# A change to a kernel

A Trainium2 kernel in Tile. Each change is traced through the code before it is run; then its result is given, and at the end why.

## The inputs

From the reference program:

~~~python
D_MODEL = 1024
BATCH = 1
SEQ = 1024
DEPTH = 2
CTX_LEN = 256
GRID_W = 64
BLOCK = 128
WINDOW = 128
ROPE_BASE = 10000.0
NORM_EPS = 1e-6
NEG_INF = -1e30
F32 = jnp.float32
MIX_W = D_MODEL
RW_HEAD = 64
RW_W = MIX_W // 4
RW_HEADS = RW_W // RW_HEAD
RW_DECAY_LORA = 32
RW_ICLR_LORA = 32
RW_GATE_LORA = 64
RW_GN_EPS = 64e-5
DF_W = MIX_W // 4
DF_HEADS = 4
DF_V = DF_W // DF_HEADS
DF_QK = DF_V // 2
GQ_W = MIX_W - RW_W - DF_W
GQ_HEAD = 64
GQ_HEADS = GQ_W // GQ_HEAD
GQ_KV = 2
GQ_GROUP = GQ_HEADS // GQ_KV
D_FF = ((8 * D_MODEL // 3 + 127) // 128) * 128
IN_SIZES = (RW_W, RW_W, RW_W, RW_GATE_LORA, 2 * RW_DECAY_LORA, 2 * RW_ICLR_LORA,
            DF_HEADS * 2 * DF_QK, DF_HEADS * 2 * DF_QK, DF_W,
            GQ_HEADS * GQ_HEAD, GQ_KV * GQ_HEAD, GQ_KV * GQ_HEAD)
IN_W = sum(IN_SIZES)
kernel_name = 'hybrid_rwkv7_diffattn_swa_prefix_dit'
_first_inputs = setup_inputs
_narrow_inputs = setup_inputs
~~~

The reference program's inputs, by name, type and shape:

~~~text
x: float32 [1, 1024, 1024]
c: float32 [1, 1024]
ctx: float32 [1, 256, 1024]
c_ctx: float32 [1024]
ada_w: float32 [2, 1024, 6144]
ada_b: float32 [2, 6144]
norm_g: float32 [2, 4, 1024]
w_in: float32 [2, 1024, 2496]
w_out: float32 [2, 1024, 1024]
rw_conv: float32 [2, 3, 768]
rw_w0: float32 [2, 2, 256]
rw_w_up: float32 [2, 2, 32, 256]
rw_a0: float32 [2, 2, 256]
rw_a_up: float32 [2, 2, 32, 256]
rw_g_up: float32 [2, 64, 256]
rw_k_k: float32 [2, 256]
rw_k_a: float32 [2, 256]
rw_r_k: float32 [2, 4, 64]
rw_ln_g: float32 [2, 256]
rw_ln_b: float32 [2, 256]
df_lambda: float32 [2, 4, 32]
df_norm_g: float32 [2, 64]
gq_sink: float32 [2, 8]
ff_w_gate: float32 [2, 1024, 2816]
ff_w_up: float32 [2, 1024, 2816]
ff_w_down: float32 [2, 2816, 1024]
ff_conv_w: float32 [2, 3, 2816]
ff_conv_b: float32 [2, 2816]
~~~

## The kernel

This version passes the check below. Parts that the changes do not touch are left out, as marked.

~~~python
import itertools
import math
from contextlib import ExitStack
import numpy as np
import concourse.bass as bass
import concourse.tile as tile
from concourse import mybir
from concourse._compat import with_exitstack
F32 = mybir.dt.float32
F32R = mybir.dt.float32r
BF16 = mybir.dt.bfloat16
I32 = mybir.dt.int32
AF = mybir.ActivationFunctionType
ALU = mybir.AluOpType
AX = mybir.AxisListType
PSUM = bass.MemoryType.PSUM
# ... lines 17 to 29 left out
DEPTH = 2
IB = 1
QR = 'sync'
QA = 'sync'
QN = 'sync'
QI = 'gpsimd'
SA = (6, 4)
SB = (7, 7)
LAG = 2
VT = ((), (1,3))
YB = 2
QB = 1
PKB = 12
SHARE = 1.0
# ... lines 44 to 50 stand in the diff
ABF = 8
NLO = "vp"
QF = "sync"
OPX = (1, 3, 5, 7)
# ... lines 55 to 61 stand in the diff
OPB = 1, 3, 3
ED = "p"
EX = "v"
EY = "v"
EZ = "p"
ES = "p"
EM = "v"
E1 = "p"
E2 = "v"
E3 = "p"
E4 = "v"
HB = 2
MRB = "od"
UFB = "ds"
ODB = 1
XB = 2
RRB = 2
PCP = ()
GRAM = 2
ADB = 0
# ... lines 82 to 91 stand in the diff
RB = 3
UB = 2
DF_HEADS = 4
DF_SCALE = 32 ** -0.5
LN2 = math.log(2.0)
GQ_SCALE = 64 ** -0.5
def host_consts():
    f = np.float32
    out = {}
    out["k_ident"] = np.eye(128, dtype=f)
    s = np.arange(64)
    strict = (s[:, None] < s[None, :]).astype(f)
# ... lines 104 to 114 left out
    same = (t[:, None] // 64) == (t[None, :] // 64)
# ... lines 116 to 124 left out
    sg = np.ones((128, 1), f)
# ... lines 126 to 130 left out
    out["k_band"] = band.reshape(128, 384)
# ... lines 132 to 135 left out
    tok = np.arange(1024)
    pos = np.stack([tok // 64, tok % 64], -1).astype(f)
    for nm, dim in (("df", 32), ("gq", 64)):
# ... lines 139 to 144 left out
        out[f"k_rope_{nm}"] = np.ascontiguousarray(
# ... lines 146 to 148 left out
class K:
    def __init__(self, ctx, tc, a, out, stop=None):
# ... lines 151 to 153 left out
        self.cp = ec(tc.tile_pool(name="const", bufs=1))
# ... lines 155 to 159 left out
    def nm(self, p):
        self.uid += 1
        return f"{p}{self.uid}"
    def sbuf(self, name, tags=(), side="left"):
        es = ExitStack()
        p = es.enter_context(self.tc.tile_pool(name=name, bufs=1, reuse_waits="tile", side=side))
        for t in tags:
            self.pools[t] = p
            es.callback(self.pools.pop, t)
        if not tags:
            self.mp = p
        return es
    def psum(self, name, banks, side="left"):
        es = ExitStack()
        self.pp = p = es.enter_context(self.tc.tile_pool(name=name, bufs=1, space=PSUM, reuse_waits="tile", side=side))
        for n, (t, k) in banks.items():
            self.banks[n] = (p, t, k)
            es.callback(self.banks.pop, n, None)
        return es
    def al(self, tag, shape, bufs=1, dt=F32, n=None):
        return self.pools.get(tag, self.mp).tile(shape, dt, tag=tag, bufs=bufs, name=self.nm(n or tag))
    def sm(self, shape, tag, bufs=2, dt=F32):
        return self.sp.tile(shape, dt, tag=tag, bufs=bufs, name=self.nm(tag))
    def bk(self, n):
        pool, tag, bufs = self.banks[n if n in self.banks else None]
        return pool.tile([128, 512], F32, tag=tag, bufs=bufs, name=self.nm(n))
    def dram(self, shape, n):
        return self.dp.tile(shape, F32, name=n, tag=n)
    def load(self, out, in_, q=None):
        (q or self.nc.sync).dma_start(out=out, in_=in_)
    def rsqrt(self, y, ss, scale, eps, n, op1=ALU.add, tag="n"):
# ... lines 191 to 195 left out
        v.tensor_scalar(out=t, in0=ss, scalar1=scale, scalar2=eps, op0=ALU.mult, op1=op1)
# ... lines 197 to 199 left out
        for _ in range(3):
# ... lines 201 to 209 left out
    def split(self, hi, lo, src, eh, el):
        nc = self.nc
        if eh == "a":
            nc.scalar.activation(hi, src, AF.Copy)
        elif eh == "v":
            nc.vector.tensor_copy(hi, src)
        else:
            nc.gpsimd.tensor_copy(hi, src)
        e = nc.vector if el == "v" else nc.gpsimd
        e.tensor_tensor(out=lo, in0=src, in1=hi, op=ALU.subtract)
    def mm3(self, out, lh, ll, rh, rl, first, last):
        mm = self.nc.tensor.matmul
        mm(out, lh, rh, start=first, stop=False)
        mm(out, lh, rl, start=False, stop=False)
        mm(out, ll, rh, start=False, stop=last)
    def consts(self):
        nc, a = self.nc, self.a
        self.ident = self.cp.tile([128, 128], F32, name="ident", tag="ident")
# ... lines 228 to 233 left out
        self.scr_gk = self.dram([2, 192, T], "scr_gk")
# ... lines 235 to 244 left out
        nc.scalar.activation(t, r, AF.Tanh, scale=0.5)
# ... lines 246 to 248 left out
        nc.tensor.transpose(ps[:, :16], t, self.ident[:16, :16])
        self.sT = self.cp.tile([128, 8, 2], F32, name="sT", tag="sT")
        nc.vector.tensor_copy(self.sT.rearrange("p k s -> p s k"), ps[:, :16].rearrange("p (s k) -> p s k", s=2))
    def ada(self, l, chunks, bufs):
        nc, a = self.nc, self.a
        for j in chunks:
            ps = self.bk("ada")
            c = slice(j * 256, j * 256 + 256)
# ... lines 257 to 271 left out
            for q in range(4):
                r = slice(32 * q, 32 * q + 2)
# ... lines 274 to 279 left out
    def ada_first(self):
        nc, a = self.nc, self.a
        rows = self.al("xj", [128, 128], 1, n="brow")[:24]
# ... lines 283 to 285 left out
        nc.tensor.transpose(pt[:, :24], rows, self.ident[:24, :24])
# ... lines 287 to 289 left out
        for j in range(4):
# ... lines 291 to 297 left out
            nc.scalar.activation(m, ps[0:2], AF.Copy)
            for k in range(4):
                c = 4 * j + k
                nc.tensor.transpose(pt[:, 2 * c:2 * c + 2], m[:, 128 * k:128 * k + 128], self.ident[:2, :2])
        m = self.sm([128, 40], "modm", 2)
        mv = m[:, 0:32].rearrange("p (s i k) -> p s i k", s=2, i=2)
        nc.vector.tensor_tensor(out=m[:, 0:32].rearrange("p (s j) -> p s j", s=2), in0=pt[:, :32].rearrange("p (j s) -> p s j", s=2),
                                in1=b[:, 0:16].unsqueeze(1).broadcast_to([128, 2, 16]), op=ALU.add)
        A = self.sm([128, 2, 8], "modA", 2)
        nc.vector.scalar_tensor_tensor(out=A, in0=mv[:, :, 1], scalar=1.0, in1=b[:, 16:24].unsqueeze(1).broadcast_to([128, 2, 8]),
                                       op0=ALU.add, op1=ALU.mult)
        return A, mv[:, :, 0]
    def modT(self, l, part):
# ... lines 311 to 317 left out
        nc.tensor.transpose(ps[:, :40], r, self.ident[:40, :40])
        m = self.sm([128, 40], "modm", 2)
        nc.vector.tensor_copy(m, ps[:, :40])
        A = self.sm([128, 2, 8], "modA", 2)
        mv = m[:, 0:32].rearrange("p (s i k) -> p s i k", s=2, i=2)
        nc.vector.scalar_tensor_tensor(
            out=A, in0=mv[:, :, 1], scalar=1.0, in1=m[:, 32:40].unsqueeze(1).broadcast_to([128, 2, 8]),
            op0=ALU.add, op1=ALU.mult)
        return A, mv[:, :, 0]
    def params(self, l):
# ... lines 328 to 337 left out
        nc.tensor.transpose(ps[:, :116], r, self.ident[:116, :116])
# ... lines 339 to 364 left out
        for t in self.Rb:
            nc.gpsimd.memset(t, 0.0)
        self.lnp = c("lnp", [128, 2, 256])
        self.load(self.lnp[:, 0], a["rw_ln_g"][l].partition_broadcast(128))
        self.load(self.lnp[:, 1], a["rw_ln_b"][l].partition_broadcast(128))
        self.gup = c("gup", [64, 256])
        self.load(self.gup, a["rw_g_up"][l])
    def at_params(self, l):
        nc, a = self.nc, self.a
        self.dng = self.sm([128, 64], "dng", 1)
        self.load(self.dng, a["df_norm_g"][l].partition_broadcast(128))
# ... lines 376 to 382 stand in the diff
        nc.vector.tensor_tensor(out=lp, in0=lv[:, 0:4:2], in1=lv[:, 1:4:2], op=ALU.mult)
        ls = self.sm([128, 4], "ls", 1)
        nc.vector.tensor_reduce(out=ls[:, 0:2], in_=lp, axis=AX.X, op=ALU.add)
        nc.scalar.activation(ls[:, 0:2], ls[:, 0:2], AF.Exp)
        li = 0.8 - 0.6 * math.exp(-0.3 * l)
        nc.vector.tensor_tensor(out=ls[:, 2:3], in0=ls[:, 1:2], in1=ls[:, 0:1], op=ALU.subtract)
        nc.vector.tensor_scalar(out=ls[:, 3:4], in0=ls[:, 2:3], scalar1=-li, scalar2=None, op0=ALU.add)
        self.nlam = ls[:, 3:4]
        nc.vector.tensor_scalar(out=self.dng, in0=self.dng, scalar1=1.0 - li, scalar2=None, op0=ALU.mult)
    def mask(self, tag, r):
        m = self.al(tag, [128, 4])
# ... lines 394 to 402 stand in the diff
            if t < NCTX:
                return self.a["ctx"][0, t * 128:(t + 1) * 128, :]
            return self.a["x"][0, (t - NCTX) * 128:(t - NCTX + 1) * 128, :]
        return self.scr_x[i][t * 128:(t + 1) * 128, :]
    def norm_hT(self, *args, **kw):
        K.together(self.norm_steps(*args, **kw))
    def norm_rows(self, src, tiles):
        nc = self.nc
        n = len(tiles)
        ss = self.sm([128, 4], "nss", 2)
        rs = self.sm([128, 4], "nrs", 2)
        xs = []
        for i, t in enumerate(tiles):
            x = self.al("x", [128, D], self.xb)
            self.load(x, self.xsrc(src, t))
            if self.rs is None:
                j = self.al("xj", [128, D], 1, BF16)
                nc.scalar.activation(j, x, AF.Square, accum_out=ss[:, i:i + 1])
            xs.append(x)
# ... lines 422 to 428 left out
    def norm_steps(self, src, tiles, A, SH, dst, one=None, hb=HB):
# ... lines 430 to 434 left out
        for k in range(KD):
            ps = self.bk("hTp")
            for i in range(n):
                nc.tensor.transpose(ps[:, i * 128:(i + 1) * 128], xs[i][:, k * 128:(k + 1) * 128], self.ident)
            p = ps[:, :w] if one is None else ps[:, one:one + 1]
            h = self.al("h", [128, 384], hb)[:, :w if one is None else 1]
            nc.scalar.activation(h, p, AF.Identity, scale=A[:, s, k:k + 1], bias=SH[:, s, k:k + 1])
            hi, lo = dst(k)
            self.split(hi, lo, h, "v", NLO[k % 2])
            yield
    GROUPS = (((2, 3, 4), (0, 1)), ((5, 6, 7), (8, 9)))
    def load_hT(self, *args):
        h = []
        K.together(self.load_steps(h, *args))
        return h
    def load_steps(self, h, src, g, half, A, SH):
        tiles = self.GROUPS[g][half]
        n = 128 * len(tiles)
        w = n
        h += [self.al("hB" if half else f"hA{g}", [128, 2, w], 8, F32R) for _ in range(KD)]
        yield from self.norm_steps(src, tiles, A, SH, lambda k: (h[k][:, 0], h[k][:, 1]))
    def wchunk(self, l, cols):
# ... lines 457 to 459 left out
        K.together(self.wsteps(out, l, cols, w2))
        return out
    def wsteps(self, out, l, cols, slots):
        for k in range(KD):
# ... lines 464 to 468 left out
            self.split(hi[:, :w], lo[:, :w], r[:, :w], "a", "v" if k % 2 else "p")
            out.append((hi, lo))
            yield
    def fm_proj(self, W, o, m, evac, g, halves):
        for i in halves:
# ... lines 474 to 478 left out
            evac(ps[:m, :n], slice(t0, t0 + n))
    def rw_proj(self, W, o, j, g, halves):
        def evac(ps, tok):
            st = self.al("stg", [128, 384], 4)[:, :tok.stop - tok.start]
            self.nc.scalar.activation(st, ps, AF.Copy)
            self.load(self.scr_raw[j][:, tok], st)
        self.fm_proj(W, o, 128, evac, g, halves)
    def rw_lora(self, W, o_gd, o_wd, g, halves):
        nc = self.nc
        def egd(ps, tok):
            st = self.al("stg", [128, 384], 4)[:64, :tok.stop - tok.start]
            nc.scalar.activation(st, ps, AF.Tanh, scale=0.5)
            nc.gpsimd.tensor_scalar(out=st, in0=st, scalar1=1.0, scalar2=0.5, op0=ALU.add, op1=ALU.mult)
            self.load(self.scr_sg[:, tok], st)
        def ewa(ps, tok):
            st = self.al("stg", [128, 384], 4)[:, :tok.stop - tok.start]
            nc.scalar.activation(st[0:64], ps[0:64], AF.Tanh)
            nc.vector.tensor_copy(st[64:128], ps[64:128])
            self.load(self.scr_wa[:, tok], st)
        self.fm_proj(W, o_wd, 128, ewa, g, (1, 0))
        self.fm_proj(W, o_gd, 64, egd, g, halves)
    def tm_proj(self, W, i, j, w):
        ps = self.bk("tm")
        c = slice(j * 128, j * 128 + 128)
# ... lines 503 to 505 left out
    def rope(self, dst, ps, tab, g, dim):
# ... lines 507 to 511 left out
        nc.vector.tensor_tensor(out=t1[:, :w].rearrange("p (g d) -> p g d", g=g), in0=pv,
                                in1=tab[:, 0:dim].unsqueeze(1).broadcast_to([128, g, dim]), op=ALU.mult)
# ... lines 514 to 517 left out
        for h in range(2):
            nc.vector.tensor_tensor(out=o5[:, :, :, h], in0=p5[:, :, :, 1 - h],
                                    in1=s4[:, :, h].unsqueeze(1).broadcast_to([128, g, 2, hf]), op=ALU.mult)
        nc.gpsimd.tensor_tensor(out=dst, in0=t1[:, :w], in1=t2[:, :w], op=ALU.add)
    def parts(self, x, src, n, w, d, scale=1.0):
# ... lines 523 to 525 left out
        if scale != 1.0:
            nc.vector.tensor_scalar(out=sv, in0=sv, scalar1=scale, scalar2=None, op0=ALU.mult)
        nc.scalar.activation(xv[:, :, 0], sv, AF.Copy)
# ... lines 529 to 532 left out
        for i0 in range(0, n, 4):
# ... lines 534 to 544 left out
    def attn_proj(self, l, g, W0=None, done=None):
# ... lines 546 to 548 left out
        for base, cols in self.ATTN:
            W = W0 if W0 and base == 0 else self.wchunk(l, cols)
            for i, j, t in [(i, j, t) for i in range(2) for j, t in enumerate(self.GROUPS[g][i])]:
# ... lines 552 to 554 left out
                tok = slice(t * 128, t * 128 + 128)
# ... lines 556 to 600 left out
    def in_rwkv(self, l, g):
        last = l == DEPTH - 1
        hv = (0,) if last and g == 0 else (1, 0)
        W = self.wchunk(l, [(512, 448)])
# ... lines 605 to 607 left out
        W = self.wchunk(l, [(0, 512)])
# ... lines 609 to 627 left out
    def in_first(self, l, src, done):
        A, SH = self.mod
# ... lines 630 to 638 left out
        for _ in self.attn_proj(l, 0, self.W0, done):
# ... lines 640 to 672 left out
        two = lambda: [[[None] * 5 for _ in range(2)] for _ in range(2)]
# ... lines 674 to 677 left out
    def rw_prep(self, st, ct, pr, last, x=""):
        nc = self.nc
        v, wc = st["v"][ct], st["wc"]
        vv, gp, act, mm = nc.vector, nc.gpsimd, nc.scalar, nc.tensor.matmul
# ... lines 682 to 688 left out
        sl = slice(c0, c0 + 256)
# ... lines 690 to 695 left out
        act.activation(sq, k, AF.Square, scale=kkw)
# ... lines 697 to 705 left out
        vv.tensor_tensor(out=th, in0=pw.rearrange("p (i d c) -> p i d c", i=2, d=2),
                         in1=w0c.unsqueeze(1).broadcast_to([128, 2, 2, 128]), op=ALU.add)
        act.activation(th, th, AF.Tanh, scale=0.5)
        yield
        thh = tmp([128, 2, 2, 128], "thh", F32R)
        act.activation(thh, th, AF.Copy, bias=1.0)
        thl = tmp([128, 2, 2, 128], "thl", F32R)
        vv.scalar_tensor_tensor(out=thl, in0=th, scalar=1.0, in1=thh, op0=ALU.add, op1=ALU.subtract)
# ... lines 714 to 719 left out
        vv.scalar_tensor_tensor(out=kk, in0=k, scalar=kkw, in1=ps[:, :256], op0=ALU.mult, op1=ALU.mult)
# ... lines 721 to 723 left out
        for d in range(2):
            mm(pa[:, d * 256:d * 256 + 256], self.lora[64:128, d * 256 + ct * 128:d * 256 + ct * 128 + 128], wa[64:128],
               start=True, stop=True)
            act.activation(ta[:, d], pa[:, d * 256:d * 256 + 256], AF.Tanh, scale=0.5,
                           bias=ph[:, 2 * d + ct:2 * d + ct + 1])
        kb2 = k.unsqueeze(1).broadcast_to([128, 2, 256])
        kd = tmp([128, 2, 256], "kd")
        act.activation(kd, ta, AF.Identity, scale=ph[:, 4 + ct:5 + ct], bias=ph[:, 6 + ct:7 + ct])
        vv.tensor_tensor(out=kd, in0=kd, in1=kb2, op=ALU.mult)
        vv.scalar_tensor_tensor(out=ta, in0=ta, scalar=1.0, in1=kk.unsqueeze(1).broadcast_to([128, 2, 256]),
                                op0=ALU.add, op1=ALU.mult)
# ... lines 735 to 768 left out
        gp.tensor_tensor(out=bs, in0=kd[:, 0], in1=kd[:, 1], op=ALU.add)
        vv.scalar_tensor_tensor(out=bs, in0=bs, scalar=rkw, in1=r, op0=ALU.mult, op1=ALU.mult)
# ... lines 771 to 778 left out
    def rw_system(self, st, ct, b, p0):
        nc = self.nc
        dst = self.scr_n[b].rearrange("(s d c h z i j) -> c d z i h s j", d=2, c=2, h=2, z=2, i=32, j=32)
        for h in range(2):
            ps = self.bk("sys")
            hp = slice(64 * h, 64 * h + 64)
# ... lines 785 to 798 left out
        vv = nc.vector if INV[self.l][b] == "v" else nc.gpsimd
# ... lines 800 to 820 left out
    def rw_gram(self, st, s):
        nc = self.nc
        mm, vv = nc.tensor.matmul, nc.vector
# ... lines 824 to 827 left out
        for d in range(2):
            c = self.chunk(d, s)
            for ct in range(2):
                x = (2 * d + ct) * 128
                for h in range(2):
                    hp = slice(64 * h, 64 * h + 64)
# ... lines 834 to 875 left out
    def rw_step(self, st, s, last):
        nc = self.nc
        mm, vv, act = nc.tensor.matmul, nc.vector, nc.scalar
# ... lines 879 to 883 left out
        if R is not None:
            if s < 19:
                Rw = self.al("Rw", [128, 4, 64], 1)
                for h in range(2):
                    hp = slice(64 * h, 64 * h + 64)
# ... lines 889 to 911 left out
        if s < 19:
            pr = self.bk("y")
            for ct, d, x in CD:
                for h in range(2):
                    hc = slice(d * 128 + 64 * h, d * 128 + 64 * h + 64)
                    mm(pr[64 * h:64 * h + 64, x + 64 * h:x + 64 * h + 64], kv[:, ct, hc], kv[:, ct, 256 + hc.start:256 + hc.stop], start=True, stop=True)
            Rn = st["R"] = self.Rb[s % len(self.Rb)]
            for h in range(2):
                hp = slice(64 * h, 64 * h + 64)
# ... lines 921 to 943 left out
    def rw_readout(self, st, tiles, tag="rt", bufs=6, end=False):
        nc = self.nc
        vv, gp, act, mm = nc.vector, nc.vector if end else nc.gpsimd, nc.scalar, nc.tensor.matmul
        tmp = lambda sh, n, dt=F32: self.al(tag, sh, bufs, dt, n)
        sl = slice(tiles[0], tiles[1] + 1, tiles[1] - tiles[0])
# ... lines 949 to 954 left out
        gp.tensor_tensor(out=xm, in0=xm, in1=x1, op=ALU.add)
        x8 = xm.rearrange("p t (a v) -> p (t a) v", v=64)
        bc = lambda ap, n: ap.unsqueeze(2).broadcast_to([128, n, 64])
        vv.tensor_reduce(out=m, in_=x8, axis=AX.X, op=ALU.add)
        vv.tensor_scalar(out=m, in0=m, scalar1=1.0 / 64, scalar2=None, op0=ALU.mult)
        gp.tensor_tensor(out=x8, in0=x8, in1=bc(m, 8), op=ALU.subtract)
# ... lines 961 to 963 left out
        vv.tensor_reduce(out=vs, in_=sq, axis=AX.X, op=ALU.add)
        self.rsqrt(rs, vs, 1.0 / 64, GEPS, 8, tag="g")
        yield
        gp.tensor_tensor(out=x8, in0=x8, in1=bc(rs, 8), op=ALU.mult)
# ... lines 968 to 978 left out
        gp.tensor_tensor(out=x8, in0=x8, in1=bv.rearrange("p t a v -> p (t a) v"), op=ALU.add)
# ... lines 980 to 983 left out
        vv.tensor_tensor(out=xm, in0=pg.rearrange("p (t c) -> p t c", t=2), in1=xm, op=ALU.mult)
# ... lines 985 to 994 left out
    def together(*gs):
        gs = list(gs)
# ... lines 997 to 1002 left out
    def beside(*gs):
        gs = list(gs)
# ... lines 1005 to 1059 left out
    def cast(self, out, in_):
        self.nc.gpsimd.dma_start(out=out, in_=in_)
    def ones(self, k, r):
        self.nc.gpsimd.memset(k[r:r + 8].bitcast(F32), 1.0)
    def max_rows(self, q, r, nm, n, mask, bank="mT"):
        nc = self.nc
        ms = self.al("ms", [128, 8], 3, F32R)
        if n < 4:
            nc.gpsimd.memset(ms.bitcast(F32), 0.0)
        nc.vector.tensor_copy(ms[:, 0:n], nm)
        nc.vector.tensor_tensor(out=ms[:, 4:4 + n], in0=nm, in1=ms[:, 0:n], op=ALU.subtract)
        ps = self.bk(bank)
        nc.tensor.matmul(ps[r:r + 8, 0:128], ms.bitcast(F32), self.ident, start=True, stop=True)
        nc.vector.tensor_tensor(out=q[r:r + 8].rearrange("p (b t) -> p b t", b=n),
                                in0=ps[r:r + 8, 0:128].unsqueeze(1).broadcast_to([8, n, 128]),
                                in1=mask[r:r + 8, 0:n].unsqueeze(2).broadcast_to([8, n, 128]), op=ALU.mult)
    def unflip(self, o, n, d, tag, bank="yT"):
        nc = self.nc
        s = self.al(tag, [65, 512], 1, n="oT")[:d]
        nc.scalar.activation(s[:, :n * 128], o[0:d, :n * 128], AF.Copy)
        ps = self.bk(bank)
        for i in range(n):
            nc.tensor.transpose(ps[:, i * d:i * d + d], s[:, i * 128:i * 128 + 128], self.ident[0:d, 0:d])
        return ps[:, :n * d].rearrange("p (t d) -> p t d", t=n)
# ... lines 1084 to 1106 left out
    def blend(*gs):
        gs = [[0.0, i, t, g] for i, (g, t) in enumerate(gs)]
# ... lines 1109 to 1127 left out
    def neg_log(self, y, L, n):
# ... lines 1129 to 1133 left out
        for _ in range(3):
            self.nc.scalar.activation(e, y, AF.Exp)
            v.tensor_tensor(out=e, in0=e, in1=L, op=ALU.mult)
            v.scalar_tensor_tensor(out=y, in0=y, scalar=1.0, in1=e, op0=ALU.add, op1=ALU.subtract)
    def df_units(self, l, late):
        nc = self.nc
        vv, act, gp, mm = nc.vector, nc.scalar, nc.gpsimd, nc.tensor.matmul
        last = l == DEPTH - 1
        units = {}
        groups = [(2, 4), (6, 4)] if last else [(0, 2), (2, 4), (6, 4)]
        for hd in range(DF_HEADS):
            hs = {}
            def head(hd=hd, hs=hs):
                self.flush(late, 0)
                k = self.al("ks", [128, 2, T], 1, F32R)
                self.cast(k[0:96], self.scr_df[1, hd].rearrange("m r t -> r m t"))
                self.ones(k, 96)
                hs["K"] = [k[:, m] for m in range(2)]
                hs["v"] = self.al("vh", [128, NT, 64], VHB)
                self.load(hs["v"], self.scr_v[hd].rearrange("(t p) d -> p t d", p=128))
            def finish(o, t0, nt, hd=hd):
# ... lines 1155 to 1157 left out
                gp.tensor_tensor(out=sq, in0=y, in1=y, op=ALU.mult)
                ss, rs = self.al("dss", [128, 4], 2)[:, :nt], self.al("drs", [128, 4], 2)[:, :nt]
                vv.tensor_reduce(out=ss, in_=sq, axis=AX.X, op=ALU.add)
                self.rsqrt(rs, ss, 1.0 / 64, NEPS, nt, tag="d")
                gp.tensor_tensor(out=sq, in0=y, in1=rs.unsqueeze(2).broadcast_to([128, nt, 64]), op=ALU.mult)
                gp.tensor_tensor(out=sq, in0=sq, in1=self.dng.unsqueeze(1).broadcast_to([128, nt, 64]), op=ALU.mult)
                self.load(self.scr_y[t0 * 128:(t0 + nt) * 128, 256 + hd * 64:320 + hd * 64].rearrange("(t p) d -> p t d", p=128), sq)
            for gi, (t0, nt) in enumerate(groups):
                nk = 2 if t0 < NCTX else NT
                us = {}
                def scores(t0=t0, nt=nt, nk=nk, us=us, hs=hs, first=gi == 0, head=head, hd=hd):
# ... lines 1169 to 1171 left out
                    tok = slice(t0 * 128, (t0 + nt) * 128)
                    q = self.al("qs", [128, 2, 512], QSB, F32R)
                    self.cast(q[0:96, :, :nt * 128], self.scr_df[0, hd, :, :, tok].rearrange("m r t -> r m t"))
                    us["q"] = [q[:, m, :nt * 128] for m in range(2)]
                    nc_ = 3 if nk > 2 else 1
                    nm, L = (self.al(n, [128, nc_, 2, nt], 3) for n in ("dnm", "dL"))
                    K2 = hs["K"]
                    def chunk(c, m, i, s):
                        act.activation(s, s, AF.Exp, bias=nm[:, c, m, i:i + 1],
                                       accum_out=L[:, c, m, i:i + 1])
                    for b in range(0, nt, 2):
                        for m in range(2):
                            s = self.bk("ds")
                            for i in range(2):
                                mm(s[:, i * 256:i * 256 + 256], us["q"][m][0:96, (b + i) * 128:(b + i) * 128 + 128], K2[m][0:96, 0:256],
                                   start=True, stop=True)
                            vv.tensor_reduce(out=nm[:, 0, m, b:b + 2], in_=s.rearrange("p (i k) -> p i k", i=2), axis=AX.X,
                                             op=ALU.max, negate=True)
# ... lines 1190 to 1194 left out
                        for i in range(b, b + 2):
                            for m in range(2):
                                for c in range(2):
                                    s = self.bk("ds")
                                    mm(s, us["q"][m][0:96, i * 128:i * 128 + 128], K2[m][0:96, 256 + 512 * c:768 + 512 * c],
                                       start=True, stop=True)
                                    vv.tensor_reduce(out=nm[:, 1 + c, m, i:i + 1], in_=s, axis=AX.X, op=ALU.max, negate=True)
# ... lines 1202 to 1204 left out
                    rows, tot = f(nm[:, 0]), f(L[:, 0])
                    if nc_ > 1:
                        rows, tot = (f(self.al(n, [128, 2, nt], 3)) for n in ("dmn", "dtot"))
                        f4 = lambda t: t.rearrange("p c m b -> p c (m b)")
                        vv.tensor_tensor(out=rows, in0=f(nm[:, 0]), in1=f(nm[:, 1]), op=ALU.min)
                        vv.tensor_tensor(out=rows, in0=rows, in1=f(nm[:, 2]), op=ALU.min)
                        vv.tensor_tensor(out=f4(nm), in0=rows.unsqueeze(1).broadcast_to([128, 3, 2 * nt]), in1=f4(nm), op=ALU.subtract)
                        act.activation(nm, nm, AF.Exp)
                        vv.tensor_tensor(out=L, in0=L, in1=nm, op=ALU.mult)
                        vv.tensor_tensor(out=tot, in0=f(L[:, 0]), in1=f(L[:, 1]), op=ALU.add)
                        vv.tensor_tensor(out=tot, in0=tot, in1=f(L[:, 2]), op=ALU.add)
# ... lines 1216 to 1218 left out
                    for m in range(2):
                        self.max_rows(us["q"][m], 96, rows[:, m * nt:m * nt + nt], nt, self.mask8d, MRB)
                    yield 0.5
                def values(t0=t0, nt=nt, nk=nk, us=us, hs=hs, finish=finish):
                    w = nt * 128
                    v = hs["v"]
                    o = self.bk("od")
                    pair = []
                    def result():
                        s = self.al("doT", [128, 512], 1)[:, :w]
                        act.activation(s, o[:, :w], AF.Copy)
                        u = self.bk(UFB)
                        for i in range(nt):
                            mm(u[:, i * 64:i * 64 + 64], s[:, i * 128:i * 128 + 128], self.fold, start=True, stop=True)
                        finish(u[:, :nt * 64].rearrange("p (t d) -> p t d", t=nt), t0, nt)
                    for j in range(nk):
                        p = self.al("p", [128, 2, 512], PTB)
                        for m in range(2):
                            s = self.bk("ds")
                            mm(s[:, :w], hs["K"][m][0:104, j * 128:j * 128 + 128], us["q"][m][0:104, :w], start=True, stop=True)
                            act.activation(p[:, m, :w], s[:, :w], AF.Exp)
                        if j in PCP:
                            gp.tensor_scalar(out=p[:, 1, :w], in0=p[:, 1, :w], scalar1=self.nlam, scalar2=None, op0=ALU.mult)
                            gp.tensor_tensor(out=p[:, 0, :w], in0=p[:, 0, :w], in1=p[:, 1, :w], op=ALU.add)
                        else:
                            vv.scalar_tensor_tensor(out=p[:, 0, :w], in0=p[:, 1, :w], scalar=self.nlam, in1=p[:, 0, :w], op0=ALU.mult, op1=ALU.add)
                        pair.append((j, p))
                        def product(pair=tuple(pair)):
                            for j, p in pair:
                                r = 64 * (j % 2)
                                mm(o[r:r + 64, :w], v[:, j], p[:, 0, :w], start=j < 2, stop=j >= nk - 2)
                            if j == nk - 1:
                                result()
                        if j % 2:
                            late.append(product)
                            pair.clear()
                        self.flush(late, DLD[l])
                        yield 1.7 if nt == 4 else 0.9
                units[hd, gi] = (scores, values, *((13.0, 17.0) if nk > 2 else (2.5, 2.0)))
        n = len(groups)
        return [units[h, g] + (0 if g else h * n,) for h in range(DF_HEADS) for g in range(n)]
    def gq_units(self, l, late):
        nc = self.nc
        vv, act, gp, mm = nc.vector, nc.scalar, nc.gpsimd, nc.tensor.matmul
# ... lines 1263 to 1268 stand in the diff
                hs["K"] = []
# ... lines 1270 to 1369 stand in the diff
        for h in range(2):
            j = self.al(junk, [128, 512], UB if junk == "fu" else 1, BF16)
            nc.scalar.activation(j, y[h], AF.Square, accum_out=ss[:, h:h + 1])
        nc.vector.tensor_tensor(out=ss[:, 2:3], in0=ss[:, 0:1], in1=ss[:, 1:2], op=ALU.add)
        self.rsqrt(rs, ss[:, 2:3], 1.0 / D, NEPS, 1, tag="o")
        for h in range(2):
            c = slice(h * 512, h * 512 + 512)
            t = self.al("cv", [128, 512], 2, n="po")
            nc.vector.scalar_tensor_tensor(out=t, in0=y[h], scalar=rs, in1=gate[:, c], op0=ALU.mult, op1=ALU.mult)
            nc.gpsimd.tensor_tensor(out=x[:, c], in0=x[:, c], in1=t, op=ALU.add)
        self.load(out, x)
    def op_weights(self, l):
        if l == DEPTH - 1:
            slots = ["wo"] * 8 + ["fwh"] * 3 + ["wo"] + ["wl"] * 3 + ["wraw"]
        else:
            slots = ["fwh"] * 3 + ["fraw"] + ["dh"] * 2 + ["dl"] * 2 + ["yacc"] * 5 + ["wl"] * 2 + ["wraw"]
        bufs = dict(fwh=3, fraw=2, wraw=3, dh=2, dl=2, yacc=5, wl=3, wo=9)
        self.W = [[], []]
        for i, t in enumerate(slots):
            h, k = divmod(i, KD)
            rt, rb = dict(wl=("wraw", 3), wraw=("xj", 1)).get(t, ("wr", 2))
            r = self.al(rt, [128, 512], rb, n="wr")
            self.load(r, self.a["w_out"][l, k * 128:(k + 1) * 128, h * 512:h * 512 + 512])
            if t == "fraw":
# ... lines 1394 to 1397 left out
            self.split(hi, lo, r, "a", "v" if k % 2 else "p")
            self.W[h].append((hi, lo))
            yield
    def outproj(self, l, src, dst, A2):
        nc = self.nc
        last = l == DEPTH - 1
        W, done = self.W, 0
        blk, todo = self.ffn_first(dst, *A2)
        rest = todo[-1][1]
        self.rs, sums = self.sm([128, NT], "rows", 2), self.sm([128, 2, NT], "rsum", 1)
# ... lines 1408 to 1410 left out
        def head(t):
            y = self.al("fraw", [128, D], 2, n="y") if last else self.al("y", [128, D], OPB[1])
# ... lines 1413 to 1416 left out
            for b in range(2):
                ps = self.bk("yTo")
                for i in range(4):
                    k = 4 * b + i
                    nc.tensor.transpose(ps[:, i * 128:i * 128 + 128], y[:, k * 128:k * 128 + 128], self.ident)
                p3 = ps.rearrange("p (k t) -> p k t", k=4)
                nc.scalar.activation(yh[:, 4 * b:4 * b + 4], p3, AF.Copy)
                nc.vector.tensor_tensor(out=yl[:, 4 * b:4 * b + 4], in0=p3, in1=yh[:, 4 * b:4 * b + 4], op=ALU.subtract)
            return x, yh, yl
        tiles = list(range(NCTX if last else 0, NT))
        nxt = head(tiles[0])
        for t in tiles:
# ... lines 1429 to 1439 left out
            def end(t=t, o=o, gate=gate, x=x, junk="xj" if t == NT - 1 else "fu"):
                self.post(o, self.sm([128, 4], "oss", 3), self.sm([128, 1], "ors", 3), gate, x,
                          self.scr_x[dst][t * 128:t * 128 + 128, :], junk)
                for h in range(2):
                    nc.scalar.activation(self.al(junk, [128, 512], UB if junk == "fu" else 1, BF16), x[:, h * 512:h * 512 + 512], AF.Square, accum_out=sums[:, h, t:t + 1])
            ready = [p for p in todo if p[1] <= done]
# ... lines 1446 to 1449 left out
            if last or t < NT - 1:
                end()
                done = t + 1
# ... lines 1453 to 1457 left out
        def finish():
            end()
            rows(rest, NT)
        return blk, finish
    FFN = (
# ... lines 1463 to 1469 left out
    def ffn_blocks(self, g):
        n = self.FFN[self.l][g][0]
        return {b: [self.al(t, [128, 2, n], 8, F32R, "h" + b) for _ in range(4)]
                for b, t in (("11", "hA0"), ("21", "hA0"), ("22", "fB"), ("T3", "fB"))}
    def ffn_first(self, src, A, SH):
        n, subs, zeros, halo, nb = self.FFN[self.l][0]
        blk = self.ffn_blocks(0)
        for half, z in zeros:
            for b in ("22", "T3") if half else ("11", "21"):
# ... lines 1479 to 1484 left out
    def ffn_rows(self, src, tiles, r=128, slots=None):
        xs = []
        for t in tiles:
            x = (self.al("x", [128, D], self.xb) if slots is None else self.al(slots, [128, D], 3, n="x"))[:r]
            self.load(x, self.xsrc(src, t)[:r])
            self.nc.vector.tensor_scalar(out=x, in0=x, scalar1=self.rs[:r, t:t + 1], scalar2=None, op0=ALU.mult)
            xs.append(x)
        return xs
    def ffn_part(self, src, tiles, segs, A, SH, blk):
# ... lines 1494 to 1497 left out
        for kk in range(4):
            low = {}
# ... lines 1500 to 1520 left out
    def ffn_second(self, src, A, SH):
        nc = self.nc
        vv, gp = nc.vector, nc.gpsimd
        n, subs, zeros, halo, _ = self.FFN[self.l][1]
# ... lines 1525 to 1533 left out
        for x, (ts, segs) in zip(xs, subs):
            for kk in range(4):
                for b, k in enumerate((kk, kk + 4)):
# ... lines 1537 to 1539 left out
                    for half, c0, t0, w in segs:
                        nc.scalar.activation(raws[kk][:, half, b, c0:c0 + w], ps[:, t0:t0 + w], AF.Identity,
                                             scale=A[:, 0, k:k + 1], bias=SH[:, 0, k:k + 1])
# ... lines 1543 to 1561 left out
    def ffn_T(self, blk):
        vv, gp = self.nc.vector, self.nc.gpsimd
# ... lines 1564 to 1586 left out
    def gate_up(self, f, order, blk, res):
        nc, a, l = self.nc, self.a, self.l
        vv, act, gp = nc.vector, nc.scalar, nc.gpsimd
        ft = lambda sh, tag, bufs, dt=F32: self.al(tag, sh, bufs, dt)
        n = self.FFN[l][0][0]
        W = 2 * n
# ... lines 1593 to 1621 left out
        P = {}
        def add(o, x, y, op=ALU.add):
            vv.tensor_tensor(out=o, in0=x, in1=y, op=op)
        for p in order:
# ... lines 1626 to 1630 left out
            if order is self.LAST:
                if p == "P6":
                    act.activation(u, ps, AF.Copy)
                elif p == "P5":
                    q = ft([128, W], *(("cv", 4) if l == DEPTH - 1 else ("fraw", 2)))
                    q2 = q.rearrange("p (a c) -> p a c", a=2)
# ... lines 1637 to 1675 left out
    def ffn_last(self, l, src, A, SH, blk, todo, rows):
        nc, a = self.nc, self.a
        vv, act, gp = nc.vector, nc.scalar, nc.gpsimd
        ft = lambda sh, tag, bufs, dt=F32: self.al(tag, sh, bufs, dt)
        n = self.FFN[l][0][0]
        W = 2 * n
# ... lines 1682 to 1718 left out
        sums, rs = self.sm([128, 3, 8], "fss", 1), self.sm([128, 8], "frs", 1)
# ... lines 1720 to 1731 left out
        for t0 in (0, 4):
# ... lines 1733 to 1737 left out
            def products(i, f, g, d):
                for h in range(2):
                    hs = slice(512 * h, 512 * h + 512)
# ... lines 1741 to 1761 left out
    def ffn(self, l, src, A, SH, dst, nxt, before):
        nc, a = self.nc, self.a
        vv, act, gp, mm = nc.vector, nc.scalar, nc.gpsimd, nc.tensor.matmul
        last = l == DEPTH - 1
        nm = self.nm
# ... lines 1767 to 1770 left out
        W = 2 * n
# ... lines 1772 to 1776 left out
        for g in range(2):
# ... lines 1778 to 1807 left out
            def down(f0, fin=iter(()), side=iter(())):
                for i, (t, c) in enumerate(tiles):
                    for h in range(2):
# ... lines 1811 to 1813 left out
                        hs = slice(h * 512, h * 512 + 512)
# ... lines 1815 to 1898 left out
            done = finish
    def run(self):
        for l in range(DEPTH):
# ... lines 1902 to 1936 left out
            units = self.df_units(l, late)
# ... lines 1938 to 2003 left out
def kernel(**inputs):
# ... lines 2005 to 2009 left out
    hc = host_consts()
    arrays, args = {}, []
    for name in ARGS + CONSTS:
        arr = np.ascontiguousarray(np.asarray(inputs[name] if name in ARGS else hc[name]))
        arrays[f"in_{name}_dram"] = arr
        args.append(nc.dram_tensor(f"in_{name}_dram", arr.shape, _mybir.dt.from_np(arr.dtype), kind="ExternalInput").ap())
    args.append(nc.dram_tensor("out_0_dram", (1, 1024, 1024), F32, kind="ExternalOutput").ap())
# ... lines 2017 to 2020 left out
~~~

## The check

Each version is built for the chip and then run in the instruction-level simulator with its race detector on. The run must end, and the outputs must be finite and agree with the reference within bounds. A version can fail by a data race, a semaphore race, a deadlock, NaN or inf, wrong values, a read of memory that it has not written, or a refusal by the build. The simulator fills memory that was never written with NaN and refuses most reads of bytes that still belong to an earlier tile. Tile gives a tile its slot at its first write; tiles of one tag take their slots in the order in which the code first writes them, while other ready work may be reordered; a deadlock over slots is found when the kernel is built.

## Change 1, to the kernel above

~~~diff
--- before.py
+++ after.py
@@ -44,7 +44,7 @@
 AHD = (0.3, 0.3)
 AHG = (0.05, 0.05)
 LEAD = (2, 2)
-GQL = (2, 2)
+GQL = (1, 1)
 ADS = (4, 4)
 HPG = (0, 0)
 HPA = (0, 0)
@@ -55,7 +55,7 @@
 VHB = 1
 QSB = 3
 PTB = 3
-GPB = 4
+GPB = 3
 TL = True
 BASE = ("hA0", "fB", "x", "xj", "h")
 DLD = (1, 1)
@@ -82,10 +82,7 @@
 HPO = (4000, 1000)
 INV = ('pvp', 'vpp')
 RSP = ""
-GXB = 2
-GDL = (4, 4)
-GHI = "v"
-GLO = "p"
+GDL = (1, 1)
 RT = "x", "x", "dr", "dh", "dl"
 NX = 2
 FA = 2
@@ -376,7 +373,7 @@
         self.sink = self.sm([128, 8], "sink", 1)
         self.load(self.sink, a["gq_sink"][l].partition_broadcast(128))
         self.nsink = self.sm([128, 8], "nsink", 1)
-        nc.vector.tensor_scalar(out=self.nsink, in0=self.sink, scalar1=-1.0 / GQ_SCALE, scalar2=None, op0=ALU.mult)
+        nc.vector.tensor_scalar(out=self.nsink, in0=self.sink, scalar1=-1.0, scalar2=None, op0=ALU.mult)
         lv = self.al("lv", [128, 4, 32])
         self.load(lv.rearrange("p a b -> p (a b)"), a["df_lambda"][l].rearrange("a b -> (a b)").partition_broadcast(128))
         lp = self.al("lp", [128, 2, 32])
@@ -394,9 +391,9 @@
         self.load(m[r:r + 8], self.a["k_mask8"])
         return m
     def gq_consts(self):
-        self.mask8 = self.mask("mask8", 64)
-        self.identr = self.al("identr", [128, 128], 1, F32R)
-        self.nc.vector.tensor_copy(self.identr, self.ident)
+        self.gfold = self.al("gfold", [128, 64])
+        for i in range(2):
+            self.nc.gpsimd.tensor_copy(self.gfold[64 * i:64 * i + 64], self.ident[64 * i:64 * i + 64, 64 * i:64 * i + 64])
         self.band3 = None
     def xsrc(self, i, t):
         if i < 0:
@@ -1263,6 +1260,7 @@
         t1 = 2 if l == DEPTH - 1 else 0
         units = []
         H = [{}, {}]
+        prev = [None]
         for qt, g in ((qt, g) for qt in range(t1, NT) for g in range(2)):
             hs = H[g]
             def head(g=g, hs=hs):
@@ -1270,100 +1268,124 @@
                 for i in range(2):
                     kk = self.al("hA0", [128, 768], 8, F32R, "kg"), self.al("fB", [128, 512], 8, F32R, "kg")
                     hs["K"].append(kk)
-                    r = 128 - 64 * i
                     for k, tok in zip(kk, (slice(0, 768), slice(768, T))):
-                        self.cast(k[0:r], self.scr_gk[g, 128 * i:128 * i + r, tok])
-                        if i:
-                            self.ones(k, 64)
+                        if i == 0:
+                            self.cast(k, self.scr_gk[g, 0:128, tok])
+                        else:
+                            self.cast(k[0:64], self.scr_gk[g, 128:192, tok])
+                            self.cast(k[64:128], self.scr_gk[g, 128:192, tok])
                 raw = self.al("hA0", [128, NT, 64], 8, n="gvr")
                 self.load(raw, self.scr_v[4 + g].rearrange("(t p) d -> p t d", p=128))
-                v = [self.al(t, [128, n, 129], b, F32R, "gv") for t, n, b in (("hA0", 5, 8), ("fB", 4, 8), ("gv", 1, 2))]
+                v = [self.al(t, [128, n, 128], b, F32R, "gv") for t, n, b in (("hA0", 5, 8), ("fB", 4, 8), ("gv", 1, 2))]
                 for x, r in zip(v, (raw[:, 0:5], raw[:, 5:9], raw[:, 9:10])):
-                    gp.memset(x[:, :, 64:65].bitcast(F32), 1.0)
-                    self.split(x[:, :, 0:64], x[:, :, 65:129], r, "v", "p")
+                    self.split(x[:, :, 0:64], x[:, :, 64:128], r, "v", "p")
                 hs["v"] = [x[:, i] for x in v for i in range(x.shape[1])]
-            us = {}
+            us = {"before": prev[0]}
+            prev[0] = us
             kts = [0, 1] + (list(range(max(qt - 1, 2), min(qt + 1, NT - 1) + 1)) if qt >= NCTX else [])
             def scores(g=g, qt=qt, kts=kts, us=us, hs=hs, head=head):
                 if qt == t1:
                     head()
                 KH, KL = hs["K"]
-                q = self.al(*(("x" if qt % 2 else "fraw", [128, 2, 512], 2) if l == DEPTH - 1 else ("x", [128, 2, 512], 3)), F32R, "gq")
-                q1, q2 = us["q1"], us["q2"] = q[:, 0], q[:, 1]
+                q = self.al("x", [128, 2, 512], self.xb, F32R, "gq")
+                q1, q2 = q[:, 0], q[:, 1]
                 if qt >= NCTX and self.band3 is None:
-                    self.band3 = self.al("band3", [128, 384], 1, F32R)
-                    self.cast(self.band3, self.a["k_band"])
+                    self.band3 = self.al("band3", [128, 384]) if l == DEPTH - 1 else self.al("cv", [128, 384], 2, n="band3")
+                    self.load(self.band3, self.a["k_band"])
                 src = self.scr_gq[qt, :, 4 * g:4 * g + 4]
                 self.cast(q1.rearrange("p (h t) -> p h t", h=4), src)
                 self.cast(q2[0:64].rearrange("p (h t) -> p h t", h=4), src[0:64])
+                self.cast(q2[64:128, 256:512].rearrange("p (h t) -> p h t", h=2), src[0:64, 2:4])
                 nloc = len(kts) - 2
                 m2 = self.al("gmx", [128, 2, 4], 2)
-                def prod(o, h, k0, n):
-                    hc = slice(h * 128, h * 128 + 128)
+                nm = us["nm"] = self.al("gnm", [128, 4], 3)
+                L = us["L"] = self.al("gL", [128, 2, 4], 3)
+                us["P"] = [None] * 4
+                hc = lambda h: slice(h * 128, h * 128 + 128)
+                def pieces(k0, n):
                     for i0, i1 in ((k0, min(k0 + n, 6)), (max(k0, 6), k0 + n)):
                         if i0 < i1:
-                            c, x = slice((i0 % 6) * 128, (i0 % 6 + i1 - i0) * 128), slice((i0 - k0) * 128, (i1 - k0) * 128)
-                            mm(o[:, x], q1[:, hc], KH[i0 // 6][:, c], start=True, stop=False)
-                            mm(o[:, x], q2[0:64, hc], KL[i0 // 6][0:64, c], start=False, stop=True)
-                for h in range(0, 4, 2):
-                    s = self.bk("gs")
-                    for i in range(2):
-                        prod(s[:, i * 256:i * 256 + 256], h + i, 0, 2)
-                    vv.tensor_reduce(out=m2[:, 0, h:h + 2], in_=s.rearrange("p (i k) -> p i k", i=2), axis=AX.X, op=ALU.max, negate=True)
-                    yield 0.5
-                if nloc:
-                    for h in range(4):
-                        s = self.bk("gs")
-                        prod(s[:, :nloc * 128], h, kts[2], nloc)
+                            yield i0 // 6, slice((i0 % 6) * 128, (i0 % 6 + i1 - i0) * 128), slice((i0 - k0) * 128, (i1 - k0) * 128)
+                def main(o, h, k, c):
+                    mm(o, q1[:, hc(h)], KH[k][:, c], start=True, stop=False)
+                def rest(o, h, k, c, half=0):
+                    r = slice(64 * half, 64 * half + 64)
+                    mm(o, q2[r, hc(h)], KL[k][r, c], start=False, stop=True)
+                for hp in ((0, 2), (1, 3)):
+                    if hp[0] and us["before"]:
+                        while not us["before"].get("done"):
+                            yield 0.3
+                    n2 = slice(hp[0], 4, 2)
+                    sl = []
+                    if nloc:
+                        sl = [self.bk("gs") for _ in hp]
+                        for k, c, x in pieces(kts[2], nloc):
+                            for s, h in zip(sl, hp):
+                                main(s[:, x], h, k, c)
+                            for s, h in zip(sl, hp):
+                                rest(s[:, x], h, k, c, h // 2)
                         b = (kts[2] - qt + 1) * 128
-                        vv.tensor_tensor_reduce(out=s[:, :nloc * 128], in0=s[:, :nloc * 128], in1=self.band3[:, b:b + nloc * 128], scale=-1.0, scalar=3.0e38,
-                                                op0=ALU.add, op1=ALU.min, accum_out=m2[:, 1, h:h + 1])
-                        yield 0.5
-                nm = us["nm"] = self.al("gnm", [128, 4], 3)
-                vv.tensor_tensor(out=nm, in0=m2[:, 0], in1=self.nsink[:, 4 * g:4 * g + 4], op=ALU.min)
-                if nloc:
-                    vv.tensor_tensor(out=nm, in0=nm, in1=m2[:, 1], op=ALU.min)
-                self.max_rows(q2, 64, nm, 4, self.mask8)
-                yield 0.3
+                        for s, h in zip(sl, hp):
+                            vv.tensor_tensor_reduce(out=s[:, :nloc * 128], in0=s[:, :nloc * 128], in1=self.band3[:, b:b + nloc * 128],
+                                                    scale=-GQ_SCALE, scalar=3.0e38, op0=ALU.add, op1=ALU.min, accum_out=m2[:, 1, h:h + 1])
+                    sc = self.bk("gs")
+                    for i, h in enumerate(hp):
+                        x = slice(256 * i, 256 * i + 256)
+                        main(sc[:, x], h, 0, slice(0, 256))
+                        rest(sc[:, x], h, 0, slice(0, 256))
+                    vv.tensor_reduce(out=m2[:, 0, n2], in_=sc.rearrange("p (i k) -> p i k", i=2), axis=AX.X, op=ALU.max, negate=True)
+                    vv.scalar_tensor_tensor(out=nm[:, n2], in0=m2[:, 0, n2], scalar=GQ_SCALE, in1=self.nsink[:, 4 * g + hp[0]:4 * g + 4:2],
+                                            op0=ALU.mult, op1=ALU.min)
+                    if nloc:
+                        vv.tensor_tensor(out=nm[:, n2], in0=nm[:, n2], in1=m2[:, 1, n2], op=ALU.min)
+                    yield 1.2
+                    for i, h in enumerate(hp):
+                        P = us["P"][h] = self.al("fraw", [128, 640], 2, n="ge") if h == 3 else self.al("ge", [128, 640], 5)
+                        if nloc:
+                            act.activation(P[:, 256:256 + nloc * 128], sl[i][:, :nloc * 128], AF.Exp, bias=nm[:, h:h + 1], scale=-1.0,
+                                           accum_out=L[:, 1, h:h + 1])
+                        act.activation(P[:, 0:256], sc[:, 256 * i:256 * i + 256], AF.Exp, bias=nm[:, h:h + 1], scale=GQ_SCALE,
+                                       accum_out=L[:, 0, h:h + 1])
+                    yield 1.2
             def values(g=g, qt=qt, kts=kts, us=us, hs=hs):
-                KH, KL = hs["K"]
-                q1, q2 = us["q1"], us["q2"]
                 o = self.bk("o")
+                n = len(kts)
                 def result():
                     es = self.al("ges", [128, 4], 2)
-                    vv.scalar_tensor_tensor(out=es, in0=us["nm"], scalar=GQ_SCALE, in1=self.sink[:, 4 * g:4 * g + 4], op0=ALU.mult, op1=ALU.add)
+                    gp.tensor_tensor(out=es, in0=us["nm"], in1=self.sink[:, 4 * g:4 * g + 4], op=ALU.add)
                     act.activation(es, es, AF.Exp)
-                    u = self.unflip(o, 4, 65, "xj")
-                    vv.tensor_tensor(out=es, in0=u[:, :, 64], in1=es, op=ALU.add)
+                    for i in range(2 if n > 2 else 1):
+                        gp.tensor_tensor(out=es, in0=us["L"][:, i], in1=es, op=ALU.add)
                     vv.reciprocal(out=es, in_=es)
+                    s = self.al("xj", [128, 512], 1, n="oT")
+                    act.activation(s, o, AF.Copy)
+                    u = self.bk("yT")
+                    for h in range(4):
+                        mm(u[:, h * 64:h * 64 + 64], s[:, h * 128:h * 128 + 128], self.gfold, start=True, stop=True)
                     y = self.al("gy", [128, 4, 64], 1)
-                    vv.tensor_tensor(out=y, in0=u[:, :, 0:64], in1=es.unsqueeze(2).broadcast_to([128, 4, 64]), op=ALU.mult)
+                    vv.tensor_tensor(out=y, in0=u[:, :256].rearrange("p (h d) -> p h d", h=4), in1=es.unsqueeze(2).broadcast_to([128, 4, 64]), op=ALU.mult)
                     self.load(self.scr_y[qt * 128:qt * 128 + 128, 512 + g * 256:768 + g * 256], y.rearrange("p h d -> p (h d)"))
                 for i, kt in enumerate(kts):
-                    s = self.bk("gs")
-                    c = slice(kt % 6 * 128, kt % 6 * 128 + 128)
-                    mask = kt >= 2 and kt != qt
-                    if mask:
-                        b = (qt - kt + 1) * 128
-                        mm(s.rearrange("p (h t) -> p h t", h=4), self.identr,
-                           self.band3[:, b:b + 128].unsqueeze(1).broadcast_to([128, 4, 128]), start=True, stop=False)
-                    mm(s, KH[kt // 6][:, c], q1, start=not mask, stop=False)
-                    mm(s, KL[kt // 6][0:72, c], q2[0:72], start=False, stop=True)
-                    x = self.al("gx", [128, 512], GXB)
+                    t = self.bk("gs")
+                    for h in range(4):
+                        nc.tensor.transpose(t[:, h * 128:h * 128 + 128], us["P"][h][:, i * 128:i * 128 + 128], self.ident)
                     p = self.al("gp", [128, 2, 512], GPB, F32R)
-                    act.activation(x, s, AF.Exp, scale=GQ_SCALE)
-                    self.split(p[:, 1], p[:, 0], x, GHI, GLO)
+                    act.activation(p[:, 1], t, AF.Copy)
+                    vv.tensor_tensor(out=p[:, 0], in0=t, in1=p[:, 1], op=ALU.subtract)
+                    if i == n - 1:
+                        us["done"] = True
                     def product(i=i, kt=kt, p=p):
                         v = hs["v"][kt]
-                        mm(o[0:65], v[:, 0:65], p[:, 1], start=i == 0, stop=False)
-                        mm(o[0:64], v[:, 65:129], p[:, 1], start=False, stop=False)
-                        mm(o[0:65], v[:, 0:65], p[:, 0], start=False, stop=i == len(kts) - 1)
-                        if i == len(kts) - 1:
+                        high = lambda: mm(o, v, p[:, 1], start=i == 0, stop=i == n - 1)
+                        low = lambda: mm(o[0:64], v[:, 0:64], p[:, 0], start=False, stop=False)
+                        for f in (low, high) if i else (high, low):
+                            f()
+                        if i == n - 1:
                             result()
                     late.append(product)
                     self.flush(late, GDL[l])
                     yield 1.4
-            units.append((scores, values, 3.3, 6.5, 0))
+            units.append((scores, values, 5.0 if len(kts) > 2 else 3.0, 1.4 * len(kts), 0))
         return units
     def post(self, y, ss, rs, gate, x, out, junk):
         nc = self.nc
~~~

### Trace

1. The hunks in order.
- `GQL` goes to (1, 1), `GPB` to 3 (tag "gp"), `GDL` to (1, 1); `GXB`, `GHI` and `GLO` are removed.
- `nsink` becomes -sink.
- `gq_consts` loses `mask8` and `identr` and gains `gfold` [128, 64].
- `head`: the low keys are loaded into both partition halves; `v` becomes 128 wide without the ones column.
- `scores`: `q` always in tag "x"; `band3` is loaded plainly, in tag "cv" for layer 0; a third q cast; three "gs" tiles per head pair; new `P` ("ge", "fraw") and `L` ("gL").
- `values`: transposes of `P` into "gs", a split read from PSUM, two matmuls into "o", a fold through "yT".

2. Does every operand of `rest` have a writer? Local heads 2 and 3 use half 1 and read `q2[64:128, 256:512]`, written by the third cast. `KL[k][64:128]` is written by the second key cast. Context `rest` uses half 0 and `q2[0:64]`, written for all four heads. `L[:, 1]` is written under `if nloc` and read only when n > 2. Every read has its writer.

3. Do the start flags break accumulation in the local scores? For qt=5, kts = [0,1,4,5,6], so `pieces(4, 3)` yields columns 0:256 (k=0), then 256:384 (k=1). In each bank the order is main(start), rest, main(start), rest. The second start clears bits only after the first piece is complete. The two heads sit in different tiles, so their groups do not interleave. In `sc`, head 0's main and rest both precede head 2's start. The sums hold.

4. Do two row tiles write one bank together? The Trainium skill, "PSUM — Partial Sum Buffer", states that TensorE writes from different row tiles of one tiling mode into one bank collide.
- `sl[0]` receives a 128-row main and a rest on rows 0:64.
- `sl[1]` receives a 128-row main and a rest on rows 64:128.
- The two 64-row writes go to separate tiles: `sl = [self.bk("gs") for _ in hp]`.
- `sc` receives only rows 0:64 after each main.
- A later `sc` that takes over the slot of `sl[1]` waits for that tile's release.
No bank holds both 64-row tiles at once.

5. Is the softmax arithmetic consistent?
- `tensor_tensor_reduce` leaves s' = -scale·(s + band) in place and its minimum in `m2[:, 1]`.
- `nm` = min(-scale·max_ctx, -sink, that minimum), which is minus the scaled maximum.
- The local exp uses `scale=-1.0`, giving exp(scale·(s + band) + nm). The context exp uses `scale=GQ_SCALE`.
- The denominator is exp(nm + sink) + L0 + L1.
`P` columns 0:256 hold kts 0 and 1 and the local tiles follow, which matches `i * 128` in `values`.

6. Is the band read in the right orientation? Scores have queries on partitions, and the read is `band3[:, b:b + nloc * 128]` with `b = (kts[2] - qt + 1) * 128`. The removed score code read the same slice for the same layout. For qt=2, b=128 and the width is 256. For qt=9, kts[2]=8, b=0 and the width is 256. For a middle tile, b=0 and the width is 384. All lie within 384.

7. Does the "o" group close correctly? For i=0, high has start and writes all 128 partitions; low then adds on 0:64. For later i, low precedes high, and the last high carries stop. n is at least 2, so start and stop fall on different matmuls. Rows 0:64 hold vh·ph + vh·pl, and rows 64:128 hold vl·ph. `gfold` stacks two 64×64 identities, each copied within its own partitions, so the fold adds the halves. Its output has queries on partitions, matching `es`.

8. Are the engines legal? The new GpSimd adds touch `es`, `nm`, `sink` and `L`, all in SBUF. The subtract has one PSUM input, `t`. The transposes are fp32 [128,128] into quarters of one bank and do not accumulate. ScalarE and VectorE both read `t`, and Tile serialises two engines on one bank.

9. Can the "ge" slots lock? Each unit takes three "ge" tiles (h=0, 2, 1) from 5 slots, and h=3 takes "fraw" with 2.
- Unit A holds 3 until its last transposes.
- Unit B's first pair takes 2, for a total of 5.
- B's second pair waits behind `while not us["before"].get("done")`, which is set after A's last transposes are issued.
- A third unit's first pair has no guard. With `GQL` = 1 it should start only after A's values, once B's scores are done, when B holds 3 and 2 are free.
The driver that uses `GQL` is left out, so the lead is taken from the constant only. In the last layer `q` has left "fraw", which frees its two slots for `P[3]`.

10. Can the "gs" banks lock? A pair holds `sl[0]`, `sl[1]` and `sc` together, because their exps need `nm`, and `nm` needs all three. Fewer than 3 slots would deadlock. The old code needed one at a time, and the bank table is left out and unchanged by this diff. With exactly 3 slots, a `t` traced at `yield 1.2` waits for a release by the exps. Those exps are traced later but depend on `nm` and a "ge" slot. Tile may reorder ready work, so the ScalarE exps can run before the copy of `t`. The release needs a free "ge" slot, which step 9 provides. The slot count itself cannot be read from the printed lines.

11. Does `band3` in "cv" block anything? It holds one of 2 slots through layer 0's attention, and `post` uses "cv" with the same count afterwards. Other users of "cv" in that phase are left out. `q` in "x" is released after the score matmuls, earlier than before, since `values` no longer reads it.

12. Space, per partition. Added: "ge" 5 × 2560 = 12800 B, `gfold` 256 B, "gL" about 100 B. Removed: "gx" 2 × 2048 = 4096 B, one "gp" slot 4096 B, `identr` 512 B, and in layer 0 `band3` 1536 B. Net growth is about 3 KiB in layer 0 and 4.5 KiB in layer 1. The pool total cannot be formed from the printed lines.

13. Removed names: `mask8`, `identr`, `GXB`, `GHI` and `GLO` have no use in the printed code; `df_units` uses `mask8d`. The "mT" bank loses its printed user.

14. Weighing. The printed lines give no fault in values, writers, flags or operands. The open risks, in the order they would be met, are SBUF space at build and a slot deadlock if "gs" has under three slots. Both rest on lines left out. The riskiest new access is the half-1 `rest` matmul on rows 64:128. It is closed by `sl = [self.bk("gs") for _ in hp]`, which gives it a separate bank, and by the third q cast, which writes its operand. The forecast is a pass, held with moderate confidence.

Verdict before the run: it passes the check (chance of passing: 57 in 100).

### Result

The version passed the check. It also gave the right result on a Trainium2 chip.

## Why change 1 passed

A near version failed with a data race:

~~~text
PsumBankConflict: PSUM bank conflict (core 0): PE WRITE(gs2386_11319) and the earlier PE WRITE(gs2386_11319) both use PSUM bank 0, partitions 0-31, and nothing orders them: the earlier instruction is PE instruction #4819 and engine PE is only synchronized with PE instructions through #4815. PSUM collision: two Tensor Engine matmuls from different row tiles (stationary operands at SBUF partitions 0 and 64, tiling mode 64x128) write the same PSUM bank quadrant (partitions 0-127 and 0-127) without ordering. The PE array runs different row tiles of one tiling mode concurrently; on trn2 this is NRT error 1004 (PSUM_COLLISION) at 4 or more fp32 columns per matmul and silently wrong sums at 1-2 col [cut]
~~~

From that version to this one:

~~~diff
--- before.py
+++ after.py
@@ -1295,6 +1295,6 @@
                 src = self.scr_gq[qt, :, 4 * g:4 * g + 4]
                 self.cast(q1.rearrange("p (h t) -> p h t", h=4), src)
-                for i in range(2):
-                    self.cast(q2[64 * i:64 * i + 64, 256 * i:256 * i + 256].rearrange("p (h t) -> p h t", h=2), src[0:64, 2 * i:2 * i + 2])
+                self.cast(q2[0:64].rearrange("p (h t) -> p h t", h=4), src[0:64])
+                self.cast(q2[64:128, 256:512].rearrange("p (h t) -> p h t", h=2), src[0:64, 2:4])
                 nloc = len(kts) - 2
                 m2 = self.al("gmx", [128, 2, 4], 2)
@@ -1309,6 +1309,6 @@
                 def main(o, h, k, c):
                     mm(o, q1[:, hc(h)], KH[k][:, c], start=True, stop=False)
-                def rest(o, h, k, c):
-                    r = slice(64 * (h // 2), 64 * (h // 2) + 64)
+                def rest(o, h, k, c, half=0):
+                    r = slice(64 * half, 64 * half + 64)
                     mm(o, q2[r, hc(h)], KL[k][r, c], start=False, stop=True)
                 for hp in ((0, 2), (1, 3)):
@@ -1321,7 +1321,8 @@
                         sl = [self.bk("gs") for _ in hp]
                         for k, c, x in pieces(kts[2], nloc):
-                            for f in (main, rest):
-                                for s, h in zip(sl, hp):
-                                    f(s[:, x], h, k, c)
+                            for s, h in zip(sl, hp):
+                                main(s[:, x], h, k, c)
+                            for s, h in zip(sl, hp):
+                                rest(s[:, x], h, k, c, h // 2)
                         b = (kts[2] - qt + 1) * 128
                         for s, h in zip(sl, hp):
~~~

The change adds 64-row matmuls on two row tiles: `rest` reads `q2[r, hc(h)]` and `KL[k][r, c]` at partitions 0:64 or 64:128. The Trainium skill, "PSUM — Partial Sum Buffer", states that writes from different row tiles into one bank can collide; the message agrees.

The exposed place is `sc`, one "gs" tile that takes both heads of a pair, at columns 0:256 and 256:512. In the near version `rest` took its rows from the head: `r = slice(64 * (h // 2), 64 * (h // 2) + 64)`. For the pair (0, 2), head 0 then used rows 0:64 and head 2 rows 64:128, both into `sc`. The message reports stationary operands at partitions 0 and 64 writing the same tile, gs2386_11319. It does not name the call, but the tile must be `sc`: each `sl` tile takes a single head, hence a single half, and the transposes into `t` use all 128 rows.

This version has `half=0` as the default, and `rest(sc[:, x], h, 0, slice(0, 256))` passes none, so `sc` sees only rows 0:64. The cast `self.cast(q2[0:64]..., src[0:64])` supplies those rows for all four heads. Only `rest(s[:, x], h, k, c, h // 2)` reaches rows 64:128, and `sl = [self.bk("gs") for _ in hp]` gives each head its own bank. The chip run also gave the right result.

The trace in hindsight. Step 4 decided it: it noted that `sc` "receives only rows 0:64 after each main" and that the two `sl` halves have separate tiles. Step 14 ranked the half-1 `rest` as riskiest and named the `sl` line; the near version failed in `sc`, which `half=0` protects.

Steps 9, 10, 11 and 12 rested on left-out lines: the driver using `GQL`, the "gs" slot count, other "cv" users and the pool total. Step 6 inferred the band layout from removed code. The result settles these doubts: the space fits, no slot deadlock arises, and the values agree.

To carry over. When a change puts 64-row matmuls on both partition halves, list for each PSUM tile which operand rows every matmul into it uses. A tile shared by two heads must take them from one row tile, even when their columns differ, if their matmuls are of one tiling mode and write the same bank quadrant with nothing ordering them.
